# A change to a kernel

A Trainium2 kernel in Tile. Each change is traced through the code before it is run; then its result is given, and at the end why.

## The inputs

From the reference program:

~~~python
D_MODEL = 1024
BATCH = 1
SEQ = 512
DEPTH = 2
N_EVEN = (DEPTH + 1) // 2
N_ODD = DEPTH // 2
A_CHUNK = 128
A_GROUPS = 4
A_WIDTH = D_MODEL // 2
A_GROUP_DIM = A_WIDTH // A_GROUPS
B_HEADS = 8
B_NOPE = 64
B_ROPE = 32
B_VDIM = 64
B_Q_RANK = 384
B_KV_RANK = 256
B_BLOCK = 128
B_WIDTH = B_HEADS * B_VDIM
ROPE_THETA = 10000.0
EVEN_IN = 2 * A_WIDTH + B_Q_RANK + B_KV_RANK + B_ROPE
C_HEADS = 4
C_DK = D_MODEL // 2 // C_HEADS
C_DV = D_MODEL // C_HEADS
C_GATE_RANK = 16
C_GATE_TAU = 16.0
C_CHUNK = 64
ODD_IN = 2 * C_HEADS * C_DK + 2 * C_HEADS * C_DV + C_GATE_RANK
D_FF = 4 * D_MODEL
ALPHA = (2.0 * DEPTH) ** 0.25
BETA = (8.0 * DEPTH) ** -0.25
LN_EPS = 1e-5
kernel_name = "hybrid_gmlp_mla_gla_deepnorm"
_drawn_inputs = setup_inputs
def setup_inputs(seed: int = 0) -> dict:
    key = jax.random.key(seed)
    ks = jax.random.split(key, 26)
    def nrm(k, shape, scale):
        return jax.random.normal(k, shape, jnp.float32) * scale
    def gain(k, shape):
        return 1.0 + nrm(k, shape, 0.02)
    d = D_MODEL
    return {
        "x": nrm(ks[0], (BATCH, SEQ, d), 1.0),
        "positions": jnp.broadcast_to(jnp.arange(SEQ, dtype=jnp.int32), (BATCH, SEQ)),
        "ln1_g": gain(ks[1], (DEPTH, d)),
        "ln1_b": nrm(ks[2], (DEPTH, d), 0.02),
        "ln2_g": gain(ks[3], (DEPTH, d)),
        "ln2_b": nrm(ks[4], (DEPTH, d), 0.02),
        "w_in_even": nrm(ks[5], (N_EVEN, d, EVEN_IN), d ** -0.5),
        "a_w_s": nrm(ks[6], (N_EVEN, A_GROUPS, A_CHUNK, A_CHUNK), A_CHUNK ** -0.5),
        "a_b_s": 1.0 + nrm(ks[7], (N_EVEN, A_GROUPS, A_CHUNK), 0.1),
        "a_ln_g": gain(ks[8], (N_EVEN, A_GROUPS, A_GROUP_DIM)),
        "a_ln_b": nrm(ks[9], (N_EVEN, A_GROUPS, A_GROUP_DIM), 0.02),
        "b_q_norm": gain(ks[10], (N_EVEN, B_Q_RANK)),
        "b_kv_norm": gain(ks[11], (N_EVEN, B_KV_RANK)),
        "b_w_uq": nrm(ks[12], (N_EVEN, B_Q_RANK, B_HEADS * (B_NOPE + B_ROPE)), B_Q_RANK ** -0.5),
        "b_w_ukv": nrm(ks[13], (N_EVEN, B_KV_RANK, B_HEADS * (B_NOPE + B_VDIM)), B_KV_RANK ** -0.5),
        "w_out_even": nrm(ks[14], (N_EVEN, A_WIDTH + B_WIDTH, d), BETA * (A_WIDTH + B_WIDTH) ** -0.5),
        "w_in_odd": nrm(ks[15], (N_ODD, d, ODD_IN), d ** -0.5),
        "c_w_gate": nrm(ks[16], (N_ODD, C_GATE_RANK, C_HEADS * C_DK), C_GATE_RANK ** -0.5),
        "c_b_gate": nrm(ks[17], (N_ODD, C_HEADS * C_DK), 0.1),
        "c_ln_g": gain(ks[18], (N_ODD, C_DV)),
        "c_ln_b": nrm(ks[19], (N_ODD, C_DV), 0.02),
        "w_out_odd": nrm(ks[20], (N_ODD, C_HEADS * C_DV, d), BETA * (C_HEADS * C_DV) ** -0.5),
        "w_ff1": nrm(ks[21], (DEPTH, d, D_FF), d ** -0.5),
        "w_ff2": nrm(ks[22], (DEPTH, D_FF, d), BETA * D_FF ** -0.5),
    }
def setup_inputs(seed=0):
    import zlib
    import numpy as np
    out = dict(_drawn_inputs(seed))
    spreads = {}
    factors = {'a_b_s': 3.214,
     'a_ln_g': 34.892,
     'a_ln_b': 31.459,
     'b_q_norm': 8.0,
     'b_kv_norm': 8.0,
     'c_b_gate': 6.236,
     'c_ln_g': 26.301,
     'c_ln_b': 25.96}
    for name, (base, spread) in spreads.items():
        noise = np.random.default_rng([zlib.crc32(name.encode()), seed]).standard_normal(out[name].shape)
        drawn = base * np.exp(spread * noise) if base else spread * noise
        out[name] = __import__('jax').numpy.asarray(drawn.astype(out[name].dtype))
    for name, factor in factors.items():
        out[name] = (out[name] * factor).astype(out[name].dtype)
    return out
~~~

## The kernel

This version passes the check below. Parts that the changes do not touch are left out, as marked.

~~~python
import itertools
import math
from collections import deque
from contextlib import ExitStack
import numpy as np
import concourse.bass as bass
import concourse.tile as tile
from concourse import mybir
from concourse._compat import with_exitstack
F32 = mybir.dt.float32
F32R = mybir.dt.float32r
I32 = mybir.dt.int32
# ... lines 13 to 15 left out
P = 128
D = 1024
S = 512
NT = S // P
KD = D // P
DFF = 4 * D
# ... lines 22 to 38 left out
WG = 1024
def two_pi_parts():
    rest, parts = 2.0 * math.pi, []
    for _ in range(3):
# ... lines 43 to 45 left out
        parts.append(c)
        rest -= c
    return parts + [float(np.float32(rest))]
class Fill:
# ... lines 50 to 53 left out
    def add(self, gen, w):
        self.q.append(gen)
        self.left += w
        return gen
    def _step(self):
        try:
            c = next(self.q[0])
# ... lines 61 to 79 left out
def trunk(ctx: ExitStack, tc: tile.TileContext, a: dict, out: bass.AP):
    nc = tc.nc
    ctx.enter_context(tc.manual_schedule(engines={mybir.EngineType.PE}))
    const = ctx.enter_context(tc.tile_pool(name="const", bufs=1))
    wp = ctx.enter_context(tc.tile_pool(name="wp", bufs=8))
    sm = ctx.enter_context(tc.tile_pool(name="sm", bufs=6))
    ps = ctx.enter_context(tc.tile_pool(name="ps", bufs=1, space=bass.MemoryType.PSUM))
    XH = const.tile([P, KD, S], F32R, name="XH")
    XL = const.tile([P, KD, S], F32R, name="XL")
# ... lines 89 to 95 left out
    cycle = itertools.cycle(["mm", "sc", "mm", "sc", "mm", "o"])
    def bank(name, tag=None):
        tag = tag or next(cycle)
        return ps.tile([P, 512], F32, tag=tag, name=name, bufs=BANKS[tag])
    def granule(src, kb, cols, pool=wp, raw=None):
        n = kb * cols
        if raw is None:
            raw = wp.tile([P, WG], F32, tag="raw", name="raw", bufs=3)
        hi = pool.tile([P, WG], F32R, tag="whi", name="whi")
        lo = pool.tile([P, WG], F32R, tag="wlo", name="wlo")
        nc.sync.dma_start(raw[:, :n].rearrange("p (k c) -> p k c", k=kb), src.rearrange("(k p) c -> p k c", p=P))
        nc.scalar.copy(hi[:, :n], raw[:, :n])
        nc.vector.tensor_tensor(lo[:, :n], raw[:, :n], hi[:, :n].bitcast(F32), ALU.subtract)
        v = lambda x: x[:, :n].rearrange("p (k c) -> p k c", k=kb)
        return v(hi), v(lo)
    def weave(a, b, n):
        live = True
        while live:
            live = False
            for g, m in ((b, 1), (a, n)):
                for _ in range(m):
                    c = next(g, None)
                    if c is None:
                        break
                    live = True
                    yield c
    def granules(w, r0, rows, kb, cols, pool=wp):
        return [granule(w[r:r + kb * P, cols], kb, cols.stop - cols.start, pool) for r in range(r0, r0 + rows, kb * P)]
    def mm3(acc, lh, ll, rh, rl, first, last):
        nc.tensor.matmul(acc, lh, rh, start=first, stop=False)
        nc.tensor.matmul(acc, lh, rl, start=False, stop=False)
        nc.tensor.matmul(acc, ll, rh, start=False, stop=last)
    def split(hi, lo, src):
        nc.scalar.copy(hi, src)
        nc.vector.tensor_tensor(lo, src, hi.bitcast(F32), ALU.subtract)
    def rsqrt_(var, n, eps=LN_EPS):
# ... lines 132 to 135 left out
        nc.vector.tensor_scalar(v, var, eps, None, ALU.add)
        nc.vector.tensor_scalar(w, var, eps, -0.5, ALU.add, ALU.mult)
        nc.vector.tensor_scalar(y.bitcast(I32), v.bitcast(I32), -0.5, MAGIC_RSQRT, ALU.mult, ALU.add)
        for _ in range(3):
# ... lines 140 to 144 left out
            nc.vector.scalar_tensor_tensor(y, t, 1.5, y, ALU.add, ALU.mult)
        return y
    def tb(t):
        return slice(t * P, (t + 1) * P)
    def to_xT(src, k0, nk, t):
        for k in range(0, nk, 4):
            m = min(4, nk - k)
            pt = bank("xt", "tp")
            for j in range(m):
                nc.tensor.transpose(pt[:, j * P:(j + 1) * P], src[:, (k + j) * P:(k + j + 1) * P], ident)
            split(XH[:, k0 + k:k0 + k + m, tb(t)], XL[:, k0 + k:k0 + k + m, tb(t)],
                  pt[:, :m * P].rearrange("p (k c) -> p k c", k=m))
# ... lines 157 to 159 left out
    def new_stats():
        return [sm.tile([P, 2, 6], F32, tag="st", name="st", bufs=8) for _ in range(NT)]
    def add_cols(t, cols, acc, first, stats=()):
        x = XN[:, t, cols]
        nc.vector.scalar_tensor_tensor(x, x, ALPHA if first else 1.0, acc, ALU.mult, ALU.add)
        n = (cols.stop - cols.start) // max(1, len(stats))
        for i, st in enumerate(stats):
            nc.vector.bn_stats(st, x[:, i * n:(i + 1) * n])
    def add_half(t, n, acc, first, stats):
        add_cols(t, slice(n * 512, (n + 1) * 512), acc, first, [stats[t][:, n]] if stats else ())
    def ln_block(t, stats):
# ... lines 171 to 173 left out
        nc.vector.scalar_tensor_tensor(x, x, mv[:, 0:1], LG, ALU.subtract, ALU.mult)
        rs = rsqrt_(mv[:, 1:2], 1)
        nc.vector.scalar_tensor_tensor(x, x, rs, LB, ALU.mult, ALU.add)
    def ln_store(t, stats):
# ... lines 178 to 183 left out
        nc.vector.tensor_scalar(w, mv[:, 1:2], LN_EPS, -0.5, ALU.add, ALU.mult)
        for c in (slice(0, 512), slice(512, D)):
            nc.vector.scalar_tensor_tensor(x[:, c], x[:, c], mv[:, 0:1], LG[:, c], ALU.subtract, ALU.mult)
        nc.vector.reciprocal(y, q)
        nc.vector.tensor_scalar(z, y, y, w, ALU.mult, ALU.mult)
        nc.vector.scalar_tensor_tensor(rs, z, 1.5, y, ALU.add, ALU.mult)
        for c in (slice(0, 512), slice(512, D)):
            nc.vector.scalar_tensor_tensor(x[:, c], x[:, c], rs, LB[:, c], ALU.mult, ALU.add)
            nc.sync.dma_start(out[tb(t), c], x[:, c])
    def norms(mm, stats, bt=None):
        for t in range(NT):
            mm(t, 0, 0, KD)
            yield
# ... lines 197 to 200 left out
            ln_block(t, stats[t])
            yield
    def block_T(t):
        to_xT(XN[:, t, :], 0, KD, t)
    def act_stat(acc, lh, ll, g, per, ks, last):
        for k in ks:
            wh, wl = g[k // per]
            mm3(acc, lh[k], ll[k], wh[:, k % per], wl[:, k % per], k == 0, k == last)
    def in_order():
        return tc.manual_schedule(engines={mybir.EngineType.DVE})
    def xblk(t):
        return [XH[:, k, tb(t)] for k in range(KD)], [XL[:, k, tb(t)] for k in range(KD)]
    HALF_S, HK_, GF = S // 2, KD // 2, 2 * P
    PRODUCTS = {"P1": ("A11", "B11"), "P2": ("A12", "B21"), "p3": ("s4", "B22"), "p4": ("A22", "t4"),
                "p5": ("s1", "t1"), "p6": ("s2", "t2"), "p7": ("s3", "t3")}
    ff_T = {}
    def ff(layer, hp, fp, xp, out_proj, prefetch):
        w1, w2 = a["w_ff1"][layer], a["w_ff2"][layer]
        NG = DFF // 2 // GF
        lo_t, hi_t = slice(0, HALF_S), slice(HALF_S, S)
# ... lines 221 to 271 stand in the diff
            if n in SUM and (g, n) not in raws:
# ... lines 273 to 288 stand in the diff
        def load2(c, n, half):
            r = half * 2048 + c * GF
            raw = wp.tile([P, WG], F32, tag="raw", name="raw", bufs=3)
            nc.sync.dma_start(raw.rearrange("p (k c) -> p k c", k=2),
                              w2[r:r + GF, n * 512:(n + 1) * 512].rearrange("(k p) c -> p k c", p=P))
# ... lines 294 to 308 stand in the diff
            nc.vector.tensor_tensor(r, r, r, ALU.mult)
            nc.vector.tensor_tensor(f(hl), r, f(hh).bitcast(F32), ALU.subtract)
# ... lines 311 to 330 stand in the diff
            X = LB[:, g % 2 * 512:(g % 2 + 1) * 512]
            bk = lambda z: banks[g, z]
            hq.setdefault(g, {})
            def step(name, needs, fn):
                if name not in done and needs <= done:
# ... lines 336 to 342 stand in the diff
                nc.vector.tensor_tensor(bk("c"), X, bk("c"), ALU.subtract)
                relu2(g, 0, 1, bk("c"))
            def c21():
                nc.vector.tensor_tensor(bk("d"), bk("d"), V, ALU.subtract)
                relu2(g, 1, 0, bk("d"))
            step("p1s", {"P1"}, lambda: nc.scalar.copy(V, bk("a")))
            step("V", {"p1s", "p6"}, lambda: nc.vector.tensor_tensor(V, bk("b"), V, ALU.subtract))
            step("X", {"V", "p5"}, lambda: nc.vector.tensor_tensor(X, V, bk("e"), ALU.subtract))
            step("C11", {"P2"}, lambda: relu2(g, 0, 0, bk("a")))
# ... lines 352 to 378 stand in the diff
        def upto(n, loads=None):
            while at["load"] < min(len(wseq), n + (LOADS if loads is None else loads)):
                w = wseq[at["load"]]
                at["load"] += 1
                (load2(*w[1:]) if w[0] == "w2" else load1(*w))
            while at["terms"] < min(len(wseq), n):
                w = wseq[at["terms"]]
                i = at["terms"]
# ... lines 387 to 411 stand in the diff
                st = sm.tile([P, 4, 6], F32, tag="st", name="st", bufs=8)
# ... lines 413 to 424 stand in the diff
            stats, accs = new_stats(), {}
# ... lines 426 to 432 stand in the diff
                pass
        (close_final if layer == DEPTH - 1 else close_blocks)()
        return got
    def even_mixer(mp):
        w_in = a["w_in_even"][0]
        KT = XN[:B_QK].rearrange("p t (h s) -> p (t h) s", s=S)
        V = mp.tile([P, NT, B_HEADS, B_VDIM], F32, name="V")
        UT = mp.tile([P, 4, S], F32, name="UT")
        GQ = mp.tile([P, 640], F32, name="GQ")
        AG, AB, CM = LG[:, :A_WIDTH], LG[:, A_WIDTH:], LB[:, 512:]
        BS = GQ[:, :512].rearrange("p (g t) -> p g t", g=A_GROUPS)
        WST = mp.tile([P, A_GROUPS, P], F32, name="WST")
        POSI = mp.tile([P, NT], I32, name="POSI")
        POS = mp.tile([P, NT], F32, name="POS")
        INV = mp.tile([P, HALF], F32, name="INV")
        ANG = mp.tile([P, NT, HALF], F32, name="ANG")
        KR_ = mp.tile([P, NT, HALF], F32, name="KRD")
        SIN = mp.tile([P, NT, HALF], F32, name="SIN")
        COS = mp.tile([P, NT, HALF], F32, name="COS")
        c0 = 2 * A_WIDTH
# ... lines 453 to 457 left out
        gkv = [granule(w_in[r:r + 2 * P, c0 + 384:c0 + 672], 2, 288, raw=UT[:, 0:2].rearrange("p f s -> p (f s)") if r == 6 * P else None)
# ... lines 459 to 465 left out
        def angles():
# ... lines 467 to 469 left out
            nc.vector.tensor_scalar(KR_, ANG, 1.0 / (2.0 * math.pi), MAGIC_ROUND, ALU.mult, ALU.add)
            nc.vector.tensor_scalar(KR_, KR_, -MAGIC_ROUND, None, ALU.add)
            for c in two_pi_parts():
                nc.vector.scalar_tensor_tensor(ANG, KR_, -c, ANG, ALU.mult, ALU.add)
# ... lines 474 to 476 left out
            nc.vector.tensor_scalar(ANG, ANG, -1.0, math.pi / 2.0, ALU.mult, ALU.add)
            nc.scalar.activation(COS, ANG, AF.Sin)
        def rope(dst, src, t, h):
            x = src.rearrange("p h (two d) -> p h two d", two=2)
# ... lines 481 to 487 left out
            nc.vector.tensor_tensor(o[:, :, 0], m1[:, :h, 0], m2[:, :h, 1], ALU.subtract)
            nc.vector.tensor_tensor(o[:, :, 1], m1[:, :h, 1], m2[:, :h, 0], ALU.add)
        chs = [mp.tile([P, 5, P], F32R, tag="ch", name="ch", bufs=NT) for _ in range(NT)]
        cls = [mp.tile([P, 5, P], F32R, tag="cl", name="cl", bufs=NT) for _ in range(NT)]
        cns, krs = {}, []
        def latent(t, g, k0, nk, n):
            acc = bank("c", "mm")
# ... lines 495 to 500 left out
            nc.vector.scalar_tensor_tensor(cn[:, :r], acc[:, :r], rs, GQ[:, k0 * P:k0 * P + r], ALU.mult, ALU.mult)
            if k0:
                kr = mp.tile([P, 1, B_ROPE], F32, tag="kr", name="kr", bufs=NT)
                rope(kr, acc[:, r:n].unsqueeze(1), t, 1)
                krs.append(kr)
            cns[t, k0] = cn
        def latent_T(t, k0, nk):
            pt = bank("ct", "tp")
            cn = cns.pop((t, k0))
            for j in range(nk):
                nc.tensor.transpose(pt[:, j * P:(j + 1) * P], cn[:, j * P:(j + 1) * P], ident)
            split(chs[t][:, k0:k0 + nk], cls[t][:, k0:k0 + nk], pt[:, :nk * P].rearrange("p (k c) -> p k c", k=nk))
# ... lines 513 to 516 left out
        def gelu2(dst, x):
            g = mp.tile([P, S], F32, tag="gl", name="gl", bufs=2)
            nc.scalar.activation(g, x, AF.Square, scale=math.sqrt(0.044715))
            nc.vector.scalar_tensor_tensor(g, g, 1.0, x, ALU.add, ALU.mult)
            nc.scalar.activation(g, g, AF.Tanh, scale=math.sqrt(2.0 / math.pi))
            nc.vector.scalar_tensor_tensor(dst, g, 1.0, x, ALU.add, ALU.mult)
        def u_gen(f, g):
            acc = bank("u", "mm")
            jc = slice(f % 2 * P, (f % 2 + 1) * P)
            for k in range(KD):
                wh, wl = g[k // 4]
                mm3(acc, wh[:, k % 4, jc], wl[:, k % 4, jc], XH[:, k], XL[:, k], k == 0, k == KD - 1)
                if k == KD - 1:
                    gelu2(UT[:, f], acc)
                yield 0.64
        vgs, ybs = {}, {}
        def v_gen(t, g):
            acc = bank("v", "mm")
            xh, xl = xblk(t)
            for k in range(KD):
                act_stat(acc, xh, xl, g, 2, [k], KD - 1)
                if k == KD - 1:
                    v_norm(t, acc)
                yield 0.64
        def v_norm(t, acc):
# ... lines 542 to 549 left out
            for i in range(A_GROUPS):
                ag = AG[:, i * P:(i + 1) * P]
                ab = AB[:, i * P:(i + 1) * P]
                nc.vector.scalar_tensor_tensor(vg[:, i], vg[:, i], mv[:, i, 0:1], ag, ALU.subtract, ALU.mult)
                nc.vector.scalar_tensor_tensor(vg[:, i], vg[:, i], rs[:, i:i + 1], ab, ALU.mult, ALU.add)
            vgs[t] = vg
        def mix(t):
            acc = bank("mix", "mm")
# ... lines 558 to 560 left out
            nc.vector.tensor_tensor(ya, acc.rearrange("p (g t) -> p g t", g=A_GROUPS), BS, ALU.add)
            nc.vector.scalar_tensor_tensor(ya, UT[:, :, tb(t)], 0.5, ya, ALU.mult, ALU.mult)
            split(XH[:, 0:4, tb(t)], XL[:, 0:4, tb(t)], ya)
        def y_T(t):
            to_xT(ybs[t], 4, 4, t)
        def mix_gen(t):
            mix(t)
            yield 0.9
        def yT_gen(t):
            y_T(t)
            yield 0.45
        qns, kns, qts = {}, {}, {}
        def kv_gen(t):
            kn = kns[t] = mp.tile([P, B_HEADS, B_QK], F32, tag="kn", name="kn", bufs=1)
            nc.gpsimd.tensor_copy(kn[:, :, B_NOPE:], krs[t].broadcast_to([P, B_HEADS, B_ROPE]))
            for n in range(2):
                acc = bank("kv", "mm")
                wh, wl = ukv[n]
                for k in range(2):
                    mm3(acc, chs[t][:, 3 + k], cls[t][:, 3 + k], wh[:, k], wl[:, k], k == 0, k == 1)
                av = acc.rearrange("p (h d) -> p h d", h=4)
                nc.scalar.copy(kn[:, 4 * n:4 * n + 4, :B_NOPE], av[:, :, :B_NOPE])
                nc.vector.tensor_copy(V[:, t, 4 * n:4 * n + 4, :], av[:, :, B_NOPE:])
                yield 1.28
        def q_gen(t):
            qn = qns[t] = mp.tile([P, B_HEADS, B_QK], F32, tag="qn", name="qn", bufs=1)
            for n in range(2):
                acc = bank("q", "mm")
                for k in range(3):
                    wh, wl = uq[n][k // 2]
                    mm3(acc[:, :384], chs[t][:, k], cls[t][:, k], wh[:, k % 2], wl[:, k % 2], k == 0, k == 2)
                av = acc[:, :384].rearrange("p (h d) -> p h d", h=4)
                nc.scalar.copy(qn[:, 4 * n:4 * n + 4, :B_NOPE], av[:, :, :B_NOPE])
                rope(qn[:, 4 * n:4 * n + 4, B_NOPE:], av[:, :, B_NOPE:], t, 4)
                yield 1.44
        def head_T(dst, src):
            for n in range(2):
                pt = bank("qkt", "tp")
                for j in range(4):
                    nc.tensor.transpose(pt[:B_QK, j * P:(j + 1) * P], src[:, 4 * n + j, :], ident)
                nc.scalar.copy(dst[:, 4 * n:4 * n + 4, :], pt[:B_QK].rearrange("p (k c) -> p k c", k=4))
                yield 0.43
        def kT_gen(t):
            yield from head_T(KT[:, :, tb(t)], kns[t])
        def qT_gen(t):
            qt = qts[t] = mp.tile([P, B_HEADS, P], F32, tag="qt", name="qt", bufs=3)
            yield from head_T(qt[:B_QK], qns[t])
        prs, pTs, os, dens = {}, {}, {}, {}
        def scores(t, h):
# ... lines 610 to 612 left out
            sc = bank("sc", "sc")
            nc.tensor.matmul(sc[:, :N], qts[t][:B_QK, h, :], KT[:, h, :N], start=True, stop=True)
            pr = prs[t, h] = mp.tile([P, S], F32, tag="pr", name="pr", bufs=3)
            mx = sm.tile([P, 1], F32, tag="mx", name="mx")
            nc.vector.tensor_tensor_reduce(pr[:, :N], sc[:, :N], CM[:, S - N:], scale=B_QK ** -0.5, scalar=-3.0e38,
                                           op0=ALU.add, op1=ALU.max, accum_out=mx)
            nc.vector.tensor_scalar(mx, mx, -1.0, None, ALU.mult)
            nc.scalar.activation(pr[:, :N], pr[:, :N], AF.Exp, bias=mx, accum_out=dens[t][:, h:h + 1])
        def probs_T(t, h):
            N = (t + 1) * P
            pr = prs.pop((t, h))
            pt = bank("pt", "tp")
            for j in range(t + 1):
                nc.tensor.transpose(pt[:, j * P:(j + 1) * P], pr[:, j * P:(j + 1) * P], ident)
            pT = pTs[t, h] = mp.tile([P, S], F32, tag="pT", name="pT", bufs=2)
            nc.scalar.copy(pT[:, :N], pt[:, :N])
        def weighted(t, h):
            if h == 0:
                os[t] = bank("o", "o").rearrange("p (h d) -> p h d", h=B_HEADS)
            pT = pTs.pop((t, h))
# ... lines 633 to 641 left out
        def heads_of(t):
            return itertools.chain(kT_gen(t), qT_gen(t))
        idle = mp.tile([P, P], F32, tag="cn", name="idle", bufs=3)
        nc.vector.memset(idle, 0.0)
        def warm(n):
            acc = bank("warm", "o")
# ... lines 648 to 662 left out
        gq = granules(w_in, 0, D, 2, slice(c0, c0 + 384))
# ... lines 664 to 670 left out
        gu = {0: granules(w_in, 0, D, 4, slice(0, 256))}
        ukv = [granule(a["b_w_ukv"][0][:, n * 512:(n + 1) * 512], 2, 512) for n in range(2)]
        uq = [[granule(a["b_w_uq"][0][k0 * P:(k0 + nk) * P, n * 384:(n + 1) * 384], nk, 384)
               for k0, nk in ((0, 2), (2, 1))] for n in range(2)]
# ... lines 675 to 678 left out
        WS = mp.tile([P, A_GROUPS, P], F32, tag="ya", name="ws", bufs=2)
# ... lines 680 to 684 left out
        wst = bank("wst", "tp")
        for g in range(A_GROUPS):
            nc.tensor.transpose(wst[:, g * P:(g + 1) * P], WS[:, g], ident)
        nc.scalar.copy(WST.rearrange("p g t -> p (g t)"), wst)
        cq_Ts = map(cq_T, (1, 2, 3))
        for g, n in ((kv_gen(0), None), (cq_Ts, 1), (u0, 3), (q_gen(0), None), (cq_Ts, 1), (u0, None), (cq_Ts, 1),
                     (weave(heads_of(0), u1, 1), None)):
            for _ in itertools.islice(g, n):
                pass
        steps = [(t, h) for t in range(NT) for h in range(B_HEADS)]
        def u_later(f):
            if f == 2:
                gu[2] = granules(w_in, 0, D, 4, slice(256, 512))
            yield from u_gen(f, gu[f // 2 * 2])
        vw = []
        def v_later(t):
            if t == 0:
                vw.extend(granules(w_in, 0, D, 2, slice(A_WIDTH, 2 * A_WIDTH)))
# ... lines 703 to 751 left out
    def out_proj_even(left):
        mix, y_T, gs0, accs = left
# ... lines 754 to 762 left out
    def odd_mixer(mp, v0_granules):
# ... lines 764 to 768 left out
        WGR = LG[:3 * R2, :S]
# ... lines 770 to 776 left out
        def nat_gen(dst, c0, n, ts, g, gated):
            for t in ts:
                acc = bank("vg", "sc")
                xh, xl = xblk(t)
                d = dst[:, t, n * 512:(n + 1) * 512]
                for k in range(KD):
                    act_stat(acc, xh, xl, g, 2, [k], KD - 1)
                    if k == KD - 1 and gated:
                        th = mp.tile([P, S], F32, tag="e", name="th", bufs=3)
                        nc.scalar.activation(th, acc, AF.Tanh, scale=0.5)
                        nc.vector.scalar_tensor_tensor(d, th, 1.0, acc, ALU.add, ALU.mult)
                    elif k == KD - 1:
                        nc.scalar.copy(d, acc)
                    if k == KD - 1:
                        done.add((gated, t, n))
                    yield 0.64
        def nat(dst, c0, n, gated=False, ts=range(NT), g=None):
            g = g or granules(w_in, 0, D, 2, slice(c0 + n * 512, c0 + (n + 1) * 512))
            yield from nat_gen(dst, c0, n, ts, g, gated)
        qks = {}
        def qk_gen(h):
            kq = qks[h] = mp.tile([P, 2 * S + 2 * WIDE[0]], F32, tag="kq", name="kq", bufs=2)
            for dst, c0, scale in ((kq[:, S:2 * S], h * P, C_DK ** -0.5), (kq[:, :S], HK + h * P, 1.0)):
                wh, wl = granule(w_in[:, c0:c0 + P], KD, P)
                acc = bank("qk", "sc")
                for k in range(KD):
                    mm3(acc, wh[:, k], wl[:, k], XH[:, k], XL[:, k], k == 0, k == KD - 1)
                    if k == KD - 1:
                        nc.scalar.mul(dst, acc, scale)
                    yield 0.64
        bs = {}
        def gates(wz):
            es = []
            for h in range(C_HEADS):
                lg = bank("lg", ("mm", "mm", "mm", "o")[h])
                nc.tensor.matmul(lg, wz[:, h * P:(h + 1) * P], wz[:, S:], start=True, stop=True)
                e = mp.tile([P, S], F32, tag="b", name="b", bufs=C_HEADS)
                la = mp.tile([P, S], F32, tag=("at", "qb", "kh", "at")[h], name="la", bufs=3)
                nc.scalar.activation(e, lg, AF.Abs, bias=BG[:, h:h + 1])
                nc.vector.tensor_scalar(la, lg, BG[:, h:h + 1], 0.0, ALU.add, ALU.min)
                nc.scalar.activation(e, e, AF.Exp, scale=-1.0)
                es.append((e, la))
            for h, (e, la) in enumerate(es):
                nc.scalar.activation(e, e, AF.Ln, bias=1.0)
                nc.vector.tensor_tensor(la, la, e, ALU.subtract)
                nc.vector.tensor_tensor_scan(e, RST, la, 0.0, ALU.mult, ALU.add)
# ... lines 823 to 825 left out
        def chunk_steps(h):
            kq, b = qks[h], bs[h]
            k_, q = kq[:, :S], kq[:, S:2 * S]
            at = mp.tile([P, NT, P], F32, tag="at", name="at", bufs=3)
            nc.gpsimd.memset(at, 0.0)
            pd = bank("pd", "tp")
            for c in range(NT):
                nc.tensor.matmul(pd[:, tb(c)], k_[:, tb(c)], q[:, tb(c)], start=True, stop=True)
            def prepare(H):
                nb = S // (2 * H)
                v4 = lambda z: z.rearrange("p (n two k) -> p n two k", two=2, k=H)
                bm = v4(b)[:, :, 0, H - 1:H].broadcast_to([P, nb, H])
                e = mp.tile([P, S], F32, tag="e", name="e", bufs=3)
                nc.vector.tensor_tensor(v4(e)[:, :, 0], bm, v4(b)[:, :, 0], ALU.subtract)
                nc.vector.tensor_tensor(v4(e)[:, :, 1], v4(b)[:, :, 1], bm, ALU.subtract)
                nc.scalar.activation(e, e, AF.Exp, scale=SC)
                x = mp.tile([P, S], F32, tag="xl", name="xl", bufs=2)
                src = kq[:, :2 * (S + H)].rearrange("p (two r) -> p two r", two=2)[:, :, :S]
                src = src.rearrange("p two (n m) -> p n two m", m=2 * H)[:, :, :, :H]
                nc.vector.tensor_tensor(v4(x), v4(e), src, ALU.mult)
                return x
            def multiply(H, x):
# ... lines 848 to 856 left out
                pl = bank("pl", "tp")
# ... lines 858 to 867 left out
            for H in WIDE + NARROW:
                x = prepare(H)
                yield
# ... lines 871 to 873 left out
            qb = mp.tile([P, S], F32, tag="qb", name="qb", bufs=3)
            e = mp.tile([P, S], F32, tag="e", name="e", bufs=3)
# ... lines 876 to 880 left out
            e2 = mp.tile([P, S], F32, tag="e", name="e2", bufs=3)
            nc.vector.tensor_tensor(c4(e2), bl.broadcast_to([P, NT, P]), c4(b), ALU.subtract)
            nc.scalar.activation(e2, e2, AF.Exp, scale=SC)
            nc.vector.tensor_tensor(e2, e2, k_, ALU.mult)
            yield
            multiply(*prev)
            yield
            pt = bank("kh", "tp")
            for c in range(NT - 1):
                nc.tensor.transpose(pt[:, tb(c)], e2[:, tb(c)], ident)
            kh = mp.tile([P, NT, P], F32, tag="kh", name="kh", bufs=3)
            nc.scalar.copy(kh[:, :NT - 1].rearrange("p c d -> p (c d)"), pt[:, :(NT - 1) * P])
            heads[h] = (at, qb, kh, ebl)
        def head_out(h, tag="mm"):
            at, qb, kh, ebl = heads[h]
            hv = slice(h * C_DV, (h + 1) * C_DV)
            st = None
            for c2 in range(0, NT, 2):
                op = bank("o1", tag).rearrange("p (c d) -> p c d", c=2)
                bst = sm.tile([P, 2, 6], F32, tag="bs", name="bs")
                mv = sm.tile([P, 2, 2], F32, tag="mv2", name="mv2")
                for c in (c2, c2 + 1):
                    o = op[:, c - c2]
                    sn = None
                    if c < NT - 1:
                        u = bank("su", "o")[:, :C_DV]
# ... lines 907 to 910 left out
                        else:
                            nc.vector.scalar_tensor_tensor(sn, st, ebl[:, c:c + 1], u, ALU.mult, ALU.add)
# ... lines 913 to 918 left out
                    yield 1.28 if 0 < c < NT - 1 else 0.85
# ... lines 920 to 927 left out
                nc.vector.tensor_tensor(z, z, bc(CB), ALU.add)
                while (True, c2 + 1, h // 2) not in done:
                    yield 0.0
# ... lines 931 to 933 left out
        for _ in range(2 * KD):
            next(v0)
        block_T(NT - 1)
        for _ in range(KD):
            next(v0)
# ... lines 939 to 944 left out
        mraw = wp.tile([P, WG], F32, tag="raw", name="mraw", bufs=3)
# ... lines 946 to 949 left out
        zraw = wp.tile([P, WG], F32, tag="raw", name="zraw", bufs=3)[:, :KD * C_GATE_RANK]
        zraw = zraw.rearrange("p (k c) -> p k c", k=KD)
        zw = wp.tile([P, WG], F32R, tag="whi", name="zw")[:, :3 * KD * R2]
        zw = zw.rearrange("p (k r two c) -> p k r two c", k=KD, r=3, two=2)
        wz = wp.tile([P, WG], F32R, tag="wlo", name="wz")[:3 * R2]
        shp = [P, KD, 3, C_GATE_RANK]
        nc.sync.dma_start(zraw, w_in[:, o_zg:].rearrange("(k p) c -> p k c", p=P))
        nc.scalar.copy(zw[:, :, :, 0], zraw.unsqueeze(2).broadcast_to(shp))
        nc.vector.tensor_tensor(zw[:, :, :, 1], zraw.unsqueeze(2).broadcast_to(shp), zw[:, :, :, 0].bitcast(F32), ALU.subtract)
        nc.scalar.copy(wz[:, :S], WGR)
        nc.vector.tensor_tensor(wz[2 * R2:, :S], WGR[2 * R2:], wz[2 * R2:, :S].bitcast(F32), ALU.subtract)
        acc = bank("zg", "sc")[:3 * R2]
        for k in range(KD):
            for x in (XH, XL):
                nc.tensor.matmul(acc, zw[:, k].rearrange("p r two c -> p (r two c)"), x[:, k],
                                 start=k == 0 and x is XH, stop=k == KD - 1 and x is XL)
        nc.scalar.copy(wz[:, S:], acc)
        nc.vector.tensor_tensor(wz[R2:2 * R2, S:], acc[R2:2 * R2], wz[R2:2 * R2, S:].bitcast(F32), ALU.subtract)
        fill.add(qk_gen(0), 10.2)
# ... lines 969 to 973 left out
        fill.add(v0, 5.1)
        fill.add(qk[1], 10.2)
        fill.add(nat(V, 2 * HK, 1), 20.5)
        fill.add(qk[2], 10.2)
        fill.add(nat(G, 2 * HK + HV, 0, True), 20.5)
        ho0 = fill.add(weave(qk[3], head_out(0), 4), 14.5)
        g1w = weave(g1, head_out(1), 4)
        fill.add(g1w, 24.8)
        fill.run(2.5)
        for h in range(C_HEADS):
# ... lines 984 to 987 left out
            for _ in chunk_steps(h):
                fill.run(SLOT)
        for _ in weave(g1w, head_out(2), 3):
            pass
        return head_out, G
    def out_proj_odd(left):
        head_out, G = left
        w = a["w_out_odd"][0]
        gs = [granules(w, 0, D, 2, slice(n * 512, (n + 1) * 512)) for n in range(2)]
        stats = new_stats()
        accs = {}
        def y_T(t, h0, nh):
            to_xT(G[:, t, h0 * C_DV:(h0 + nh) * C_DV], 2 * h0, 2 * nh, t)
        def part(t, n):
            acc = bank("op", "mm")
            for k in range(4):
                act_stat(acc, *xblk(t), gs[n], 2, [k], KD - 1)
                yield 0.64
            accs[t, n] = acc, 4
        def early():
            y_T(0, 0, 2)
            yield 0.43
            y_T(1, 0, 2)
            yield 0.43
            yield from part(0, 0)
            y_T(2, 0, 2)
            yield 0.43
            y_T(3, 0, 2)
            yield 0.43
            yield from part(1, 0)
            yield from part(0, 1)
        for _ in weave(early(), head_out(3, "sc"), 2):
            pass
        load_ln(a["ln1_g"][1], a["ln1_b"][1])
        steps = out_steps(gs, stats, accs)
        with in_order():
            y_T(0, 2, 2)
            y_T(1, 2, 2)
            next(steps)
            y_T(2, 2, 2)
            y_T(3, 2, 2)
        return steps
    v0_cols = 2 * C_HEADS * C_DK
    load_v0 = lambda: granules(a["w_in_odd"][0], 0, D, 2, slice(v0_cols, v0_cols + 512))
    with tc.tile_pool(name="m0", bufs=1) as mp:
# ... lines 1033 to 1044 stand in the diff
    i = np.arange(P)
    causal = np.zeros((P, S), np.float32)
    causal[:, S - P:] = np.where(i[None, :] <= i[:, None], 0.0, NEG)
    masks = np.zeros((P, 5, P), np.float32)
    s, t = i[:, None], i[None, :]
    masks[:, 0] = (s // WIDE[-1] < t // WIDE[-1]) | (s == t)
    for n, H in enumerate(NARROW):
        masks[:, n + 1] = (s // (2 * H) == t // (2 * H)) & (s % (2 * H) < H) & (t % (2 * H) >= H)
    reset = np.ones(S, np.float32)
    reset[::P] = 0.0
    inv = (ROPE_THETA ** (-np.arange(HALF, dtype=np.float64) / HALF)).astype(np.float32)
    return {"c_ident": np.eye(P, dtype=np.float32), "c_causal": causal, "c_masks": masks.reshape(P, 5 * P), "c_reset": reset, "c_inv": inv}
_INS = ["x", "positions", "ln1_g", "ln1_b", "ln2_g", "ln2_b", "w_in_even", "a_w_s", "a_b_s", "a_ln_g", "a_ln_b",
        "b_q_norm", "b_kv_norm", "b_w_uq", "b_w_ukv", "w_out_even", "w_in_odd", "c_w_gate", "c_b_gate", "c_ln_g",
        "c_ln_b", "w_out_odd", "w_ff1", "w_ff2"]
def kernel(**inputs):
    import concourse.bacc as bacc
    from concourse.bass_utils import run_bass_kernel_spmd
    nc = bacc.Bacc("TRN2", target_bir_lowering=False, num_devices=1, dynamic_dma_scratch_size=1024)
    arrays, args = {}, {}
    consts = shape_constants()
# ... lines 1066 to 1069 left out
    out = nc.dram_tensor("out_0", (1, S, D), F32, kind="ExternalOutput").ap()
# ... lines 1071 to 1074 left out
~~~

## The check

Each version is built for the chip and then run in the instruction-level simulator with its race detector on. The run must end, and the outputs must be finite and agree with the reference within bounds. A version can fail by a data race, a semaphore race, a deadlock, NaN or inf, wrong values, a read of memory that it has not written, or a refusal by the build. The simulator fills memory that was never written with NaN and refuses most reads of bytes that still belong to an earlier tile. Tile gives a tile its slot at its first write; tiles of one tag take their slots in the order in which the code first writes them, while other ready work may be reordered; a deadlock over slots is found when the kernel is built.

## Change 1, to the kernel above

~~~diff
--- before.py
+++ after.py
@@ -221,51 +221,60 @@
         lo_k, hi_k = slice(0, HK_), slice(HK_, KD)
         ops = {"A11": (XH[:, lo_k, lo_t], XL[:, lo_k, lo_t]), "A12": (XH[:, hi_k, lo_t], XL[:, hi_k, lo_t]),
                "A22": (XH[:, hi_k, hi_t], XL[:, hi_k, hi_t]), "s1": (XH[:, lo_k, hi_t], XL[:, lo_k, hi_t])}
-        for n in ("s2", "s3", "s4"):
-            ops[n] = (xp.tile([P, HK_, HALF_S], F32R, tag=n + "h", name="sh"),
-                      xp.tile([P, HK_, HALF_S], F32R, tag=n + "l", name="sl"))
-        xr = {}
-        def operand(n, t, src):
+        xr, kept = {}, []
+        ops["A21"] = ops["s1"]
+        def operand(n, t, src, which=(0, 1)):
             h, l = (z[:, :, (t % 2) * P:(t % 2 + 1) * P] for z in ops[n])
-            split(h, l, src)
+            src = src.rearrange("p (k c) -> p k c", k=HK_)
+            if 0 in which:
+                nc.scalar.copy(h, src)
+            if 1 in which:
+                nc.vector.tensor_tensor(l, src, h.bitcast(F32), ALU.subtract)
         def x_T(t):
-            v = lambda z: z.rearrange("p (k c) -> p k c", k=HK_)
-            pts = []
+            if t < 2:
+                xs = [fp.tile([P, S], F32, tag="x", name="xr", bufs=4) for _ in range(2)]
+            else:
+                if t == 2:
+                    kept.append(xp.tile([P, 2, 2, S], F32, tag="xk", name="xr2"))
+                xs = [kept[0][:, t - 2, h] for h in range(2)]
             for h in range(2):
                 pt = bank("xt", "tp")
                 for j in range(HK_):
                     nc.tensor.transpose(pt[:, tb(j)], XN[:, t, (h * HK_ + j) * P:(h * HK_ + j + 1) * P], ident)
-                pts.append(pt)
-            if t < 2:
-                for h, pt in enumerate(pts):
-                    xr[t, h] = fp.tile([P, S], F32, tag="q", name="xr")
-                    nc.scalar.copy(xr[t, h], pt)
-                    operand(("A11", "A12")[h], t, v(pt))
-                return
-            s1, s2 = (fp.tile([P, S], F32, tag="q", name="sx") for _ in range(2))
-            s3, s4 = xr[t - 2, 0], xr[t - 2, 1]
-            nc.vector.tensor_tensor(s3, s3, pts[0], ALU.subtract)
-            nc.scalar.copy(s1, pts[1])
-            nc.vector.tensor_tensor(s1, s1, pts[0], ALU.subtract)
-            nc.vector.tensor_tensor(s2, s3, pts[1], ALU.add)
-            operand("s1", t, v(s1))
-            operand("s3", t, v(s3))
-            nc.vector.tensor_tensor(s4, s2, s4, ALU.subtract)
-            operand("s2", t, v(s2))
-            operand("s4", t, v(s4))
-            operand("A22", t, v(pts[1]))
+                xr[t, h] = xs[h]
+                nc.scalar.copy(xs[h], pt)
+                operand(f"A{1 + t // 2}{1 + h}", t, xs[h], (0, 1) if t < 2 else (0,))
+        def x_lo(t):
+            for h in range(2):
+                operand(f"A{1 + t // 2}{1 + h}", t, xr[t, h], (1,))
+        def x_sums():
+            for n in ("s2", "s3", "s4"):
+                ops[n] = (xp.tile([P, HK_, HALF_S], F32R, tag=n + "h", name="sh"),
+                          xp.tile([P, HK_, HALF_S], F32R, tag=n + "l", name="sl"))
+            for n, x, y, op in (("s3", (0, 0), (2, 0), ALU.subtract), ("s1", (2, 1), (2, 0), ALU.subtract),
+                                ("s2", (0, 0), (2, 1), ALU.add), ("s4", (2, 1), (0, 1), ALU.subtract)):
+                for t in range(2):
+                    i, j = xr[x[0] + t, x[1]], xr[y[0] + t, y[1]]
+                    to = i if n == "s3" else j
+                    nc.vector.tensor_tensor(to, i, j, op)
+                    operand(n, t, to)
+                yield
         ff_T["now"] = x_T
         w1v = lambda i, j, g: w1[i * 512:(i + 1) * 512, j * 2048 + g * GF:j * 2048 + (g + 1) * GF].rearrange(
             "(k p) c -> p k c", p=P)
-        raws, got_w = {}, {}
+        raws, got_w, kept2 = {}, {}, {}
         BLOCK = {"B11": (0, 0), "B12": (0, 1), "B22": (1, 1), "B21": (1, 0)}
         SUM = {"t1": ("B11", "B12"), "t3": ("B12", "B22"), "t2": ("t1", "B22"), "t4": ("t2", "B21")}
         def load1(g, n):
-            for m in {"B11": ("B11", "B12"), "B21": ("B21",), "t1" if g < 2 else "B22": ("B22",)}.get(n, ()):
-                if g < 2 and m in ("B21", "B22"):
+            for m in (n,) if g == 0 else {"B11": ("B11", "B12"), "B21": ("B21",), "B22": ("B22",)}.get(n, ()):
+                if g == 0 and m != "B22":
                     raw = wp.tile([P, WG], F32, tag="raw", name="raw", bufs=3)
+                elif g == 0 or m in ("B11", "B12"):
+                    raw = xp.tile([P, WG], F32, tag="cr", name="cr", bufs=2)
                 else:
-                    raw = xp.tile([P, WG], F32, tag="cr", name="cr", bufs=4)
+                    if g not in kept2:
+                        kept2[g] = xp.tile([P, 2, WG], F32, tag="xk", name="cr2")
+                    raw = kept2[g][:, m == "B21"]
                 raws[g, m] = raw
                 nc.sync.dma_start(raw.rearrange("p (k c) -> p k c", k=HK_), w1v(*BLOCK[m], g))
         def sum1(g, n):
@@ -273,16 +282,22 @@
                 x, y = SUM[n]
                 raws[g, n] = raws[g, x]
                 nc.vector.tensor_tensor(raws[g, n], raws[g, x], raws[g, y], ALU.add)
-        def terms1(g, n, early):
+        def pair(spare=None):
+            if spare is not None:
+                return [xp.tile([P, WG], F32R, tag=t, name="ws", **({"bufs": 2} if t == "cr" else {})) for t in spare]
+            return wp.tile([P, WG], F32R, tag="whi", name="whi"), wp.tile([P, WG], F32R, tag="wlo", name="wlo")
+        EARLY = {"B11": ("s2h", "s2l"), "B21": ("s3h", "s3l"), "B12": ("s4h", "s4l")}
+        LAST = [("s4h", "s4l"), ("s3h", "s3l"), ("s2h", "s2l"), ("cr", "cr")]
+        def terms1(g, n):
             sum1(g, n)
             raw = raws[g, n]
-            if early:
+            if (g, n) == (0, "B22"):
                 his = [hp.tile([P, HK_, P], F32R, tag="hh", name="wh") for _ in range(2)]
                 los = [hp.tile([P, HK_, P], F32R, tag="hl", name="wl") for _ in range(2)]
                 for j in range(2):
                     split(his[j], los[j], raw.rearrange("p (k c) -> p k c", k=HK_)[:, :, tb(j)])
             else:
-                hi, lo = wp.tile([P, WG], F32R, tag="whi", name="whi"), wp.tile([P, WG], F32R, tag="wlo", name="wlo")
+                hi, lo = pair(EARLY[n] if g == 0 else None)
                 split(hi, lo, raw)
                 his, los = ([z.rearrange("p (k c) -> p k c", k=HK_)[:, :, tb(j)] for j in range(2)] for z in (hi, lo))
             got_w[g, n] = his, los
@@ -294,15 +309,18 @@
             raws["w2", c, n, half] = raw
         def terms2(c, n, half):
             raw = raws.pop(("w2", c, n, half))
-            hi, lo = wp.tile([P, WG], F32R, tag="whi", name="whi"), wp.tile([P, WG], F32R, tag="wlo", name="wlo")
+            hi, lo = pair(LAST[(c - NG + 2) * 2 + half] if c >= NG - 2 and n == 1 else None)
             split(hi, lo, raw)
             v = lambda x: x.rearrange("p (k c) -> p k c", k=2)
             got_w["w2", c, n, half] = v(hi), v(lo)
         hq = {}
+        turns = itertools.cycle("xq")
+        def scratch(g):
+            return fp.tile([P, S], F32, name="r", **({"tag": "x", "bufs": 4} if g and next(turns) == "x" else {"tag": "q"}))
         def relu2(g, i, j, src, into=None):
             hh = hp.tile([P, 2, HALF_S], F32R, tag="hh", name="hh")
             hl = hp.tile([P, 2, HALF_S], F32R, tag="hl", name="hl")
-            r = into if into is not None else fp.tile([P, S], F32, tag="q", name="r")
+            r = into if into is not None else scratch(g)
             f = lambda z: z.rearrange("p j t -> p (j t)")
             nc.scalar.activation(r, src, AF.Relu)
             nc.scalar.activation(f(hh), r, AF.Square)
@@ -311,20 +329,29 @@
             hq[g][i, j] = hh, hl
         banks, state = {}, {}
         RELEASED = {"P1": "a", "P2": "a", "p3": "c", "p4": "d", "p5": "e", "p6": "b", "p7": "d"}
+        def mul(acc, op, w, first):
+            xh, xl = ops[op]
+            his, los = w
+            for j in range(2):
+                d = acc[:, j * HALF_S:(j + 1) * HALF_S]
+                for k in range(HK_):
+                    for i, (l, r) in enumerate(((his[j][:, k], xh[:, k]), (his[j][:, k], xl[:, k]), (los[j][:, k], xh[:, k]))):
+                        nc.tensor.matmul(d, l, r, start=first and j == k == i == 0, stop=j == 1 and k == HK_ - 1 and i == 2,
+                                         skip_group_check=True)
+        def plain(i, j, k):
+            hq.setdefault(0, {})
+            if k == 0:
+                banks[0, i, j] = bank("f1")
+            mul(banks[0, i, j], f"A{i + 1}{k + 1}", got_w[0, f"B{k + 1}{j + 1}"], k == 0)
+            if k == 1:
+                relu2(0, i, j, banks[0, i, j])
         def product(g, n):
             first = (g, RELEASED[n]) not in banks
             if first:
                 banks[g, RELEASED[n]] = bank("f1")
             acc = banks[g, RELEASED[n]]
             op, w = PRODUCTS[n]
-            xh, xl = ops[op]
-            his, los = got_w.pop((g, w))
-            for j in range(2):
-                d = acc[:, j * HALF_S:(j + 1) * HALF_S]
-                for k in range(HK_):
-                    for i, (l, r) in enumerate(((his[j][:, k], xh[:, k]), (his[j][:, k], xl[:, k]), (los[j][:, k], xh[:, k]))):
-                        nc.tensor.matmul(d, l, r, start=first and j == k == i == 0, stop=j == 1 and k == HK_ - 1 and i == 2,
-                                         skip_group_check=True)
+            mul(acc, op, got_w.pop((g, w)), first)
             done = state.setdefault(g, set())
             done.add(n)
             V = LG[:, g % 2 * 512:(g % 2 + 1) * 512]
@@ -336,7 +363,7 @@
                     done.add(name)
                     fn()
             def c22():
-                r = fp.tile([P, S], F32, tag="q", name="c22")
+                r = scratch(g)
                 nc.vector.tensor_tensor(r, X, bk("d"), ALU.subtract)
                 relu2(g, 1, 1, r, r)
             def c12():
@@ -352,27 +379,30 @@
             step("C22", {"X", "p7"}, c22)
             step("C12", {"X", "p3"}, c12)
             step("C21", {"V", "C22", "p4"}, c21)
-        def ff2_mm(c, t, n, acc, k0, k1):
+        def ff2_half(c, n, t):
+            acc = bank("f2")
             i, tc_ = t // 2, slice(t % 2 * P, (t % 2 + 1) * P)
-            for k in range(k0, k1):
+            for k in range(4):
                 hh, hl = hq[c][i, k // 2]
                 wh, wl = got_w["w2", c, n, k // 2]
                 mm3(acc, hh[:, k % 2, tc_], hl[:, k % 2, tc_], wh[:, k % 2], wl[:, k % 2], k == 0, k == 3)
-        def ff2_half(c, n, t):
-            acc = bank("f2")
-            ff2_mm(c, t, n, acc, 0, 4)
             add_half(t, n, acc, c == 0, None)
-        FIRST = ("P1", "P2", "p5", "p7", "p6", "p3", "p4")
         LATER = ("P1", "p3", "p5", "p7", "p6", "P2", "p4")
-        slots = [(g, n) for n in FIRST[:2] for g in range(2)] + [(g, n) for g in range(2) for n in FIRST[2:]]
-        wseq = [(g, n) for n in ("B11", "B21") for g in range(2)]
-        wseq += [(g, n) for g in range(2) for n in ("t1", "t3", "t2", "B22", "t4")]
-        for c in range(NG):
-            slots += [("w2", c, n, t) for n in range(2) for t in range(NT)] if c < NG - 1 else []
-            wseq += [("w2", c, n, h) for n in range(2) for h in range(2)]
-            if c + 2 < NG:
-                slots += [(c + 2, n) for n in LATER]
-                wseq += [(c + 2, n) for n in ("B11", "B22", "t1", "t3", "t2", "B21", "t4")]
+        slots, wseq = [], []
+        def put_group(g):
+            slots.extend((g, n) for n in LATER)
+            wseq.extend((g, n) for n in ("B11", "B22", "t1", "t3", "t2", "B21", "t4"))
+        def put_chunk(c):
+            slots.extend(("w2", c, n, t) for n in range(2) for t in range(NT))
+            wseq.extend(("w2", c, n, h) for n in range(2) for h in range(2))
+        wseq += [(0, n) for n in ("B11", "B21", "B12", "B22")]
+        put_chunk(0)
+        put_group(1)
+        for c in range(1, NG - 2):
+            put_group(c + 1)
+            put_chunk(c)
+        put_group(NG - 1)
+        wseq += [("w2", c, n, h) for n in range(2) for c in (NG - 2, NG - 1) for h in range(2)]
         place = {w: i for i, w in enumerate(wseq)}
         at = {"load": 0, "terms": 0}
         LOADS, TERMS = 6, 6
@@ -387,25 +417,41 @@
                 at["terms"] += 1
                 if i + 1 < at["load"] and wseq[i + 1][0] != "w2":
                     sum1(*wseq[i + 1])
-                (terms2(*w[1:]) if w[0] == "w2" else terms1(*w, i < 4))
+                (terms2(*w[1:]) if w[0] == "w2" else terms1(*w))
         todo = 0
         for _ in out_proj:
             todo += 1
             upto(min(todo, 4), 2)
+        for n, (i, j, k) in enumerate(itertools.product(range(2), repeat=3)):
+            upto(4 + max(0, n - 1))
+            plain(i, j, k)
+            if n == 1:
+                x_T(NT - 1)
+                x_lo(NT - 2)
+                x_lo(NT - 1)
+        sums = x_sums()
         for i, s in enumerate(slots):
             if s[0] == "w2":
                 need = max(place["w2", s[1], s[2], 1], place["w2", s[1], s[2], 0])
-                upto(min(need + 1 + TERMS, need + 1 + 2 * (s[3] + 1)))
+                if s[1] == 0:
+                    next(sums, None)
+                    upto(max(need + 1, 8 + i // 2))
+                else:
+                    upto(min(need + 1 + TERMS, need + 1 + 2 * (s[3] + 1)))
                 ff2_half(s[1], s[2], s[3])
                 continue
-            upto(place[s[0], PRODUCTS[s[1]][1]] + 1 + (TERMS if i > 3 else i))
+            upto(place[s[0], PRODUCTS[s[1]][1]] + 1 + min(TERMS, 2 + s[0]))
             product(*s)
-            if i == 0:
-                x_T(NT - 1)
         upto(len(wseq))
         load_ln(a["ln2_g"][layer], a["ln2_b"][layer])
         got = prefetch() if prefetch else None
-        c = NG - 1
+        def close_mm(t, n, acc, o, m, k0, k1):
+            i, tc_ = t // 2, slice(t % 2 * P, (t % 2 + 1) * P)
+            for k in range(k0, k1):
+                c = NG - 2 + k // 4
+                hh, hl = hq[c][i, k // 2 % 2]
+                wh, wl = got_w["w2", c, n, k // 2 % 2]
+                mm3(acc, hh[:, k % 2, tc_], hl[:, k % 2, tc_], wh[:, k % 2, o:o + m], wl[:, k % 2, o:o + m], k == 0, k == KD - 1)
         def close_final():
             for t in range(NT):
                 last = t == NT - 1
@@ -413,12 +459,7 @@
                 for cols in (slice(0, 512), slice(512, 768), slice(768, D)) if last else (slice(0, 512), slice(512, D)):
                     m = cols.stop - cols.start
                     acc = bank("f2")[:, :m]
-                    i, tc_ = t // 2, slice(t % 2 * P, (t % 2 + 1) * P)
-                    n, o = cols.start // 512, cols.start % 512
-                    for k in range(4):
-                        hh, hl = hq[c][i, k // 2]
-                        wh, wl = got_w["w2", c, n, k // 2]
-                        mm3(acc, hh[:, k % 2, tc_], hl[:, k % 2, tc_], wh[:, k % 2, o:o + m], wl[:, k % 2, o:o + m], k == 0, k == 3)
+                    close_mm(t, cols.start // 512, acc, cols.start % 512, m, 0, KD)
                     add_cols(t, cols, acc, False, [st[:, i] for i in range(cols.start // 256, cols.stop // 256)])
                 ln_store(t, st)
         def close_blocks():
@@ -426,7 +467,7 @@
             def mm(t, n, k0, k1):
                 if k0 == 0:
                     accs[n] = bank("f2")
-                ff2_mm(c, t, n, accs[n], k0 // 2, k1 // 2)
+                close_mm(t, n, accs[n], 0, 512, k0, k1)
                 if k1 == KD:
                     add_half(t, n, accs[n], False, stats)
             for _ in norms(mm, stats):
@@ -1033,12 +1074,12 @@
         left = even_mixer(mp)
         with in_order():
             steps = out_proj_even(left)
-    with (tc.tile_pool(name="h0", bufs=8) as hp, tc.tile_pool(name="f0", bufs=6) as fp,
+    with (tc.tile_pool(name="h0", bufs=8) as hp, tc.tile_pool(name="f0", bufs=2) as fp,
           tc.tile_pool(name="x0", bufs=1) as xp, in_order()):
         v0 = ff(0, hp, fp, xp, steps, load_v0)
     with tc.tile_pool(name="m1", bufs=1) as mp:
         steps = out_proj_odd(odd_mixer(mp, v0))
-    with (tc.tile_pool(name="h1", bufs=8) as hp, tc.tile_pool(name="f1", bufs=6) as fp,
+    with (tc.tile_pool(name="h1", bufs=8) as hp, tc.tile_pool(name="f1", bufs=2) as fp,
           tc.tile_pool(name="x1", bufs=1) as xp, in_order()):
         ff(1, hp, fp, xp, steps, None)
 def shape_constants():
~~~

### Trace

1. The diff, in order.
 - `operand` and `x_T` are rewritten; `x_lo` and `x_sums` are new. Tag "x" in `fp` has 4 × 2 KiB. Tag "xk" in `xp` is an 8 KiB tile. A21 aliases s1. The s2/s3/s4 tiles are created late.
 - `load1`: group 0 uses "raw" plus one "cr" tile for B22. Later groups use "cr" (now 2 buffers) for B11/B12 and "xk" for B22/B21.
 - `pair`, `EARLY`, `LAST`, `terms1`, `terms2`: weight terms borrow s2h…s4l and "cr".
 - `scratch`: relu scratch alternates between "x" and "q".
 - `mul`, `plain`: group 0 becomes eight plain products in banks from `bank("f1")`.
 - `slots` and `wseq` are rebuilt, as are the `upto` lookaheads.
 - `close_mm`: the last two chunks accumulate together, k = 0..7.
 - Pools f0/f1 go from 6 to 2 buffers.

2. Space. `fp` held 6 × 2 KiB = 12 KiB of "q". It now holds 2 × 2 KiB of "q" and 4 × 2 KiB of "x", again 12 KiB. `xp` held 6 × 4 KiB of s tiles and 4 × 4 KiB of "cr" = 40 KiB. It now holds 24 + 2 × 4 + one "xk" of 2·2·512·4 = 8 KiB, also 40 KiB. The `cr2` tile [P,2,1024] F32 is 8 KiB, the same size as `xr2`. No growth.

3. Values of the sums. Before: s3 = A11−A21, s1 = A22−A21, s2 = s3+A22, s4 = s2−A12. In `x_sums`, s3 is written over `xr[t,0]`, s1 over `xr[2+t,0]`, s2 = (s3)+(A22) over `xr[2+t,1]`, and s4 = s2−`xr[t,1]` over `xr[t,1]`. Each input is read before it is overwritten, and the formulas agree.

4. A21 shares XH/XL with s1. Is it overwritten too soon? `plain(1,j,0)` reads A21 on the tensor queue. The s1 write comes from `next(sums)`, which is emitted after all eight `plain` calls, and the dependency is tracked. A22's low half comes from `x_lo` at n == 1, before `plain(1,0,1)`. The rewrite is ordered after the reads.

5. EARLY tiles against the s tiles. B11 sits in s2h/s2l, B21 in s3, B12 in s4. Their last readers are the `plain` calls, and `x_sums` allocates only afterwards. Each tag has one slot, and the old readers all stand earlier in the code, so this handover moves forward only.

6. "hh"/"hl" with 8 buffers. B22 of group 0 takes 2, g0 takes 4, and g1's first two fill the 8. g1's other two need B22's slots, free after `plain(1,1,1)`. g2 needs g0's, free after chunk 0. g3 needs g1's, free after chunk 1, which stands before `put_group(3)`. Group 7 needs chunk 5's, which also stands before it.

7. "xk" has one slot. First tile: `kept.append(xp.tile([P, 2, 2, S], F32, tag="xk", name="xr2"))`, written in `x_T(2)`. Second: `kept2[g] = xp.tile([P, 2, WG], F32, tag="xk", name="cr2")` for g = 1, first written by the DMA of `load1(1, "B22")`. Question: are all readers of `xr2` emitted on the vector queue before anything on that queue needs the g = 1 tile?

8. Readers of `xr2`: the copies' operands in `x_T`, then `x_lo(2)` and `x_lo(3)` at n == 1, then `x_sums`, which reads `xr[2,*]` and `xr[3,*]` in s3, s1, s2 and s4. `sums = x_sums()` is a generator and runs nothing until `next(sums, None)` in the slot loop. Its last access to `xr2` is the s4 step, on the fourth `next`, at i = 3 of chunk 0.

9. Places in `wseq`: 0..3 are (0,B11), (0,B21), (0,B12), (0,B22). 4..7 are the four w2 entries of chunk 0. 8 is (1,B11) and 9 is (1,B22).

10. The `plain` loop calls `upto(4 + max(0, n - 1))`. For n = 0,1: 4. n = 2: 5. n = 3: 6. n = 4: 7. n = 5: 8. n = 6: 9, which emits the terms of index 8, (1,B11), held in "cr". n = 7: 10, which emits the terms of index 9, `terms1(1, "B22")`. All of this precedes the first `next(sums, None)`.

11. `terms1(1,"B22")` takes the branch `hi, lo = pair(...)` and `split(hi, lo, raw)`. The raw is `kept2[1][:, 0]`. The split puts on the vector engine `nc.vector.tensor_tensor(lo, src, hi.bitcast(F32), ALU.subtract)`, which reads the B22 data in "xk" and also waits on a scalar copy of it.

12. Can the vector queue let `x_sums` past it? `ff` runs under `in_order()`, which is `tc.manual_schedule(engines={mybir.EngineType.DVE})`, so vector instructions keep code order. The Trainium skill's PSUM page also gives the VectorE queue as strict FIFO. The subtraction therefore stands ahead of every `x_sums` instruction.

13. The cycle: the subtraction of (1,B22) needs the DMA into `cr2`. The DMA needs the only "xk" slot. That slot is freed only after all accessors of `xr2`, including the `x_sums` vector instructions. Those stand behind the subtraction. Could `xr2` be freed earlier? Its s1, s2 and s4 results are written in place and read back by `operand`, so it is live into `x_sums`.

14. Would the slot-loop bound have avoided it? `upto(max(need + 1, 8 + i // 2))` reaches 10 only at i = 4, one step after s4. That bound fits the lifetime of `xr2`, but the `plain` loop has already reached 10 at n = 7.

15. Remaining places. "cr": (0,B22), then B11/B12 of g1. The third tile needs the first, whose terms stand at index 3, so it is forward. B11 of g2 needs t4 of g1, also earlier in vector order. LAST: index 11 after g7's start reuses s4 at the P2 slot, after p3. s3 is reused at the p4 slot, after p7. s2 and "cr" come in `upto(len(wseq))`. "x" scratch starts at g = 1, after `x_sums`. `close_mm` starts at k == 0 and stops at k == KD−1 = 7. None of these adds a fault.

16. Weighing: the one-slot cycle over "xk" depends on no timing and occurs in `ff(0)`. It arises when slots are assigned, before any value is computed. The forecast is that the build finds a deadlock between the load of B22 for group 1 and the sums that still hold `xr2`.

Verdict before the run: it deadlocks (chance of passing: 4 in 100).

### Result

The version deadlocked.

~~~text
DeadlockException: Deadlock detected!
Tile cr_2711 (needed by I-2712, InstDMACopy from kernel.py::279) is waiting for a slot of tag 'cr' (without tag= or offset=, a tile's tag is its name) of pool 'x0' (bufs=2); all of that tag's slots are held by cr_2473, cr_2475.
Tile cr2_2477 (needed by I-2478, InstDMACopy from kernel.py::279) is waiting for a slot of tag 'xk' of pool 'x0' (bufs=1); all of that tag's slots are held by xr2_2429.
Tile raw_3146 (needed by I-3147, InstDMACopy from kernel.py::307) is waiting for a slot of tag 'raw' (without tag= or offset=, a tile's tag is its name) of pool 'wp' (bufs=3); all of that tag's slots are held by raw_3067, raw_3105, raw_3144.
If the tiles on a line above must be live at the same time, raise bufs= for their tag or give some of them another tag.
  line 1112, in kernel: with tile.TileContext(nc) as tc:
~~~

## Trying a fix

Step 13 found this fault: `cr2_2477` waits for the one "xk" slot, held by `xr2_2429`; the `cr` and `raw` lines follow from it. A repair must keep `terms1(1, "B22")` behind the fourth `next(sums, None)`; capping the `plain` lookahead at 9 does so.

~~~diff
--- before.py
+++ after.py
@@ -424,5 +424,5 @@
             upto(min(todo, 4), 2)
         for n, (i, j, k) in enumerate(itertools.product(range(2), repeat=3)):
-            upto(4 + max(0, n - 1))
+            upto(min(9, 4 + max(0, n - 1)))
             plain(i, j, k)
             if n == 1:
~~~

Index 9 is now first split at i = 4 of chunk 0, after s4 at i = 3, so every vector reader of `xr2` stands ahead of it. No tile is added. Index 8 reads only "cr", and at most seven "whi" pairs from indices 4 to 10 are live in chunk 0, against eight slots. The remaining risk is a bank or numerical fault in the rebuilt schedule that the deadlock hid; it looks small. Chance of passing: 85 in 100.

The patched version passed the check.

The run confirms that the deadlock is gone and that nothing it hid fails this check; the patched version was not run on a chip. The patch cures the fault. It gives up splitting (1, "B22") beside the last `plain` product. "A repair must keep" is too strong: a second "xk" buffer would also break the cycle with that order left as it was, for 8 KiB more, whose room the printed lines do not show. Advancing `sums` before `upto(10)` would be another way to keep the order.

## Why change 1 failed

The rule comes from the code: with one slot and a fixed DVE order, every vector access to the old tile has to be emitted before any vector instruction that needs the new one. Before the change the two uses shared no slot: `x_T` formed the sums itself in "q" tiles of `fp`, and B22 and B21 were loaded into "raw" or a "cr" tag of four buffers.

On a chip. The build stops while the instructions are being ordered, so no program exists and nothing reaches a chip.

The trace in hindsight. The forecast was right. Step 10 decided it; steps 12 and 13 close the cycle.

Step 13 is false in part: "Its s1, s2 and s4 results are written in place". Only s1 and s2 land in `xr2`; s4 goes to `xr[t,1]`, an "x" tile, and merely reads `xr2`, as step 3 had it. The cycle stands. Step 15 names a later release than the tile needs in "B11 of g2 needs t4 of g1": that tile can take the slot of (1, "B12"), last read by t3 at index 11, and it is the tile of B12 of g2 that waits for t4. Both stand earlier in vector order, so its conclusion holds.

The patched version passed, so the handovers weighed in steps 5, 6 and 15 hold in the simulator, and no second fault showed.

To carry over. When the only slot of a tag passes from one tile to the next, compare the furthest index that each lookahead call can reach with the last access of the old tile, in the fixed order of the engine that does both.
